# A change to a kernel

A Trainium2 kernel in raw Bass. Each change is traced through the code before it is run; then its result is given, and at the end why.

## The inputs

From the reference program:

~~~python
D_MODEL = 1024
BATCH = 1
SEQ = 256
DEPTH = 1
GRID_W = 64
WIN_H = 8
WIN_W = 16
NA_HEADS = 8
NA_HEAD_DIM = 64
NA_WIDTH = NA_HEADS * NA_HEAD_DIM
SG_GROUPS = 4
SG_GROUP_DIM = 128
SG_WIDTH = SG_GROUPS * SG_GROUP_DIM
SG_CHUNK = 128
IN_COLS = 3 * NA_WIDTH + 2 * SG_WIDTH + 2 * D_MODEL
PEER_HEADS = 8
PEER_N_KEYS = 128
PEER_N_EXPERTS = PEER_N_KEYS * PEER_N_KEYS
PEER_KEY_DIM = 256
PEER_HALF = PEER_KEY_DIM // 2
PEER_TOPK = 16
PEER_BLOCK = 128
DN_ALPHA = (2 * DEPTH) ** 0.25
DN_BETA = (8 * DEPTH) ** -0.25
LN_EPS = 1e-5
kernel_name = "hybrid_natten_sgu_peer_deepnorm"
_drawn_inputs = setup_inputs
def setup_inputs(seed: int = 0) -> dict:
    key = jax.random.key(seed)
    ks = jax.random.split(key, 20)
    f32 = jnp.float32
    nrm = lambda k, shp, sc: jax.random.normal(k, shp, f32) * sc
    L = DEPTH
    return {
        "x": nrm(ks[0], (BATCH, SEQ, D_MODEL), 1.0),
        "w_in": nrm(ks[1], (L, D_MODEL, IN_COLS), D_MODEL ** -0.5),
        "na_rpb": nrm(ks[2], (L, NA_HEADS, 2 * WIN_H - 1, 2 * WIN_W - 1), 0.1),
        "sg_norm_g": 1.0 + nrm(ks[3], (L, SG_WIDTH), 0.02),
        "sg_norm_b": nrm(ks[4], (L, SG_WIDTH), 0.02),
        "sg_spatial_w": nrm(ks[5], (L, SG_GROUPS, SG_CHUNK, SG_CHUNK), SG_CHUNK ** -0.5),
        "sg_spatial_b": 1.0 + nrm(ks[6], (L, SG_GROUPS, SG_CHUNK), 0.02),
        "w_branch_na": nrm(ks[7], (L, NA_WIDTH, D_MODEL), NA_WIDTH ** -0.5),
        "w_branch_sg": nrm(ks[8], (L, SG_WIDTH, D_MODEL), SG_WIDTH ** -0.5),
        "w_out": nrm(ks[9], (L, D_MODEL, D_MODEL), DN_BETA * D_MODEL ** -0.5),
        "ln1_g": 1.0 + nrm(ks[10], (L, D_MODEL), 0.02),
        "ln1_b": nrm(ks[11], (L, D_MODEL), 0.02),
        "peer_wq": nrm(ks[12], (L, D_MODEL, PEER_HEADS * PEER_KEY_DIM), D_MODEL ** -0.5),
        "peer_subkeys1": nrm(ks[13], (L, PEER_N_KEYS, PEER_HALF), PEER_HALF ** -0.5),
        "peer_subkeys2": nrm(ks[14], (L, PEER_N_KEYS, PEER_HALF), PEER_HALF ** -0.5),
        "peer_u": nrm(ks[15], (L, PEER_N_EXPERTS, D_MODEL), D_MODEL ** -0.5),
        "peer_v": nrm(ks[16], (L, PEER_N_EXPERTS, D_MODEL), DN_BETA),
        "ln2_g": 1.0 + nrm(ks[17], (L, D_MODEL), 0.02),
        "ln2_b": nrm(ks[18], (L, D_MODEL), 0.02),
    }
def setup_inputs(seed=0):
    import zlib
    import numpy as np
    out = dict(_drawn_inputs(seed))
    spreads = {}
    factors = {'na_rpb': 2.869,
     'sg_norm_g': 3.716,
     'sg_norm_b': 3.712,
     'sg_spatial_b': 3.512,
     'ln2_g': 2.87,
     'ln2_b': 2.903}
    for name, (base, spread) in spreads.items():
        noise = np.random.default_rng([zlib.crc32(name.encode()), seed]).standard_normal(out[name].shape)
        drawn = base * np.exp(spread * noise) if base else spread * noise
        out[name] = __import__('jax').numpy.asarray(drawn.astype(out[name].dtype))
    for name, factor in factors.items():
        out[name] = (out[name] * factor).astype(out[name].dtype)
    return out
~~~

## The kernel

This version passes the check below. Parts that the changes do not touch are left out, as marked.

~~~python
import math
import concourse.bass as bass
from concourse import mybir
F32 = mybir.dt.float32
F32R = mybir.dt.float32r
U32 = mybir.dt.uint32
ALU = mybir.AluOpType
ACT = mybir.ActivationFunctionType
AX_X = mybir.AxisListType.X
P = 128
D = 1024
T = 256
TB = T // P
KD = D // P
HEADS, DH = 8, 64
# ... lines 16 to 20 left out
KW = W5 // P
# ... lines 22 to 24 left out
TOPK = 16
# ... lines 26 to 33 left out
NPRE = 44
GROUP = 4
ROUNDS = (NB - NPRE) // GROUP
BODY = 4
AHEAD = 2
FILLS = 24
FILL_BLOCK = NB - FILLS
ZEROS = 512
STARTING = 15
# ... lines 43 to 49 stand in the diff
JOBS = []
for _c, _n in enumerate(CHUNKS):
    if _n in ("na", "sg"):
        JOBS += [(_n + "0", [2 * _c]), (_n + "1", [2 * _c + 1])]
    else:
        JOBS.append((_n, [2 * _c, 2 * _c + 1]))
JOB = {n: j for j, (n, _) in enumerate(JOBS)}
JOB_OF_HC = {h: j for j, (_, hs) in enumerate(JOBS) for h in hs}
LAST_HC = {j: hs[-1] for j, (_, hs) in enumerate(JOBS)}
# ... lines 59 to 65 stand in the diff
PICKS_AT = {HC["w1"]: [0, 1], HC["w1"] + 1: [2], HC["w2"] + 1: [3, 4], HC["w3"]: [5]}
ROUTE_AT = {HC["w2"]: 0, HC["w3"] + 1: 1}
PICKED = 6
BATCHES = ((0, 1, 0, 1), (1, 2, 0, 1), (0, 2, 1, 2), (0, 2, 2, 4), (0, 2, 4, 6), (0, 2, 6, 8))
# ... lines 70 to 84 left out
def splits_by(cost):
    return int((NPRE - 2) * cost / ALL_COST + 1e-6)
EXP_AFTER = [min(NPRE, 3 + splits_by(batch_costs(n) + pick_costs(6 * BATCHES[n][3]) - pick_costs(6 * BATCHES[n - 1][3])))
# ... lines 88 to 92 left out
def hybrid_block(nc, x, w_in, na_rpb, sg_norm_g, sg_norm_b, sg_spatial_w, sg_spatial_b, w_branch_na,
# ... lines 94 to 99 left out
    ident = sb("ident", [P, P], 0)
    iota = sb("iota", [P, P], 512)
    act_hi = sb("act_hi", [P, KD, T], 1 * K1, F32R)
    act_lo = sb("act_lo", [P, KD, T], 9 * K1, F32R)
    xres = sb("xres", [P, TB, D], 17 * K1)
    w_raw = sb("w_raw", [P, 2, 2 * KW * W5], 25 * K1)
    w_hi = sb("w_hi", [P, 2, KW, W5], 57 * K1, F32R)
    w_lo = sb("w_lo", [P, 2, KW, W5], 73 * K1, F32R)
    qT = sb("qT", [P, KW, T], 89 * K1)
    kT = sb("kT", [P, KW, T], 93 * K1)
# ... lines 110 to 152 left out
    uT_hi = sb("uT_hi", [P, 4, KD, P], 169 * K1, F32R)
    uT_lo = sb("uT_lo", [P, 4, KD, P], 185 * K1, F32R)
# ... lines 155 to 180 left out
    ln1bT = small[:, 96:104]
    ps = nc.psum_tensor("ps", [P, 8, 512], F32).__enter__()
    weights = nc.dram_tensor("expert_weights", (NB * P, T), F32)
    table = weights.ap()
# ... lines 185 to 196 stand in the diff
             "ysgT_lo_done", "merged_sum", "mrg_hi_done", "mrg_lo_done", "ln_var", "ln_std", "shift_ready", "first_normed", "second_normed", "x1T_done", "scaled", "x1_ready", "ln1T_in",
             "act_hi_done", "act_lo_done", "pq_first", "pqT_first", "key_scores", "sc_copied", "soft_in", "soft_exp", "route_done",
             "zero_set", "zeroed", "scattered0", "scattered1", "g_in0", "g_in1", "g_in2", "g_in3",
             "g_fill_in0", "g_fill_in1", "g_fill_in2", "g_fill_in3", "fill_hid", "fill_done",
             "u_in0", "u_in1", "u_in2", "u_in3", "v_in0", "v_in1", "v_in2", "v_in3", "u_read", "u_turned", "uT_hi_done", "uT_lo_done", "v_hi_done",
             "v_lo_done", "a_done", "act_done", "hid_done", "hid_m", "hid_h", "y_first", "y_half", "y_done", "out_ready",
# ... lines 203 to 211 left out
        def wait(self, n=None):
# ... lines 213 to 215 left out
    def chunk_source(n):
        if n in COL0:
            return w_in[0, :, COL0[n]:COL0[n] + W5].rearrange("(p k) n -> p k n", p=P)
        if n in ("na", "sg"):
            w = w_branch_na if n == "na" else w_branch_sg
            return w[0].rearrange("(k p) n -> p k n", p=P)
        c = int(n[1]) * W5
        if n[0] == "w":
            return peer_wq[0, :, c:c + W5].rearrange("(p k) n -> p k n", p=P)
        return w_out[0, :, c:c + W5].rearrange("(k p) n -> p k n", p=P)
    def half_source(hc):
        c = hc // 2
        raw = w_raw[:, c % 2, :]
        if CHUNKS[c] in ("na", "sg"):
            return raw.rearrange("p (k n) -> p k n", k=KW)[:, :, (hc % 2) * W5:(hc % 2 + 1) * W5]
        return raw.rearrange("p (k n) -> p k n", k=KD)[:, (hc % 2) * KW:(hc % 2 + 1) * KW, :]
# ... lines 232 to 234 left out
    def _(sp):
# ... lines 236 to 242 left out
        for c, n in enumerate(CHUNKS):
            if c >= 2:
                sp.wait_ge(s["w_lo_done"], 2 * (c - 1))
            dst = w_raw[:, c % 2, :].rearrange("p (k n) -> p k n", k=KW if n in ("na", "sg") else KD)
            if c == 0:
                sp.dma_start(dst[:, 0:KW // 2, :], chunk_source(n)[:, 0:KW // 2, :]).then_inc(s["w_first"], 16)
# ... lines 249 to 258 stand in the diff
            if c == 2:
                sp.dma_start(bsT, sg_spatial_b[0].rearrange("g p -> p g"),
                             allow_slow_non_contiguous=True).then_inc(s["bs_in"], 16)
                sp.dma_start(sgn_g[:], sg_norm_g[0:1, :].broadcast_to([P, W5])).then_inc(s["sgn_in"], 16)
# ... lines 263 to 265 left out
            if c == 5:
                sp.dma_start(ln1g[:], ln1_g[0:1, :].broadcast_to([P, D])).then_inc(s["ln1_in"], 16)
                sp.dma_start(ln1b[:], ln1_b[0:1, :].broadcast_to([P, D])).then_inc(s["ln1_in"], 16)
                sp.dma_start(ln1gT, ln1_g[0].rearrange("(p k) -> p k", k=KD)).then_inc(s["ln1T_in"], 16)
                sp.dma_start(ln1bT, ln1_b[0].rearrange("(p k) -> p k", k=KD)).then_inc(s["ln1T_in"], 16)
        def load_u(b, slot):
            sp.dma_start(u_raw[:, slot, :], u_dram[bass.ds(b * P, P), :]).then_inc(s[f"u_in{slot}"], 16)
        def load_u_squares(b, slot):
            rows = u_dram[bass.ds(b * P, P), :].rearrange("(c i) (a m) -> a i c m", c=NQ, a=NQ)
            for a in range(NQ):
                sp.dma_start(u_raw[a * Q:(a + 1) * Q, slot, :].rearrange("p (c m) -> p c m", c=NQ), rows[a]) \
                    .then_inc(s[f"u_in{slot}"], 16)
        def load_v(b, slot):
            sp.dma_start(v_raw[:, slot, :], v_dram[bass.ds(b * P, P), :]).then_inc(s[f"v_in{slot}"], 16)
        def load_g_second(b, slot):
            sp.dma_start(g_in[:, slot, P:T], table[bass.ds(b * P, P), P:T]).then_inc(s[f"g_in{slot}"], 16)
# ... lines 282 to 285 left out
        def load_g(b, slot):
            sp.dma_start(g_in[:, slot, :], table[bass.ds(b * P, P), :]).then_inc(s[f"g_in{slot}"], 16)
        sp.wait_ge(s["mrg_lo_done"], 2)
        for n in range(2):
            load_u(block_of(n), n)
        for n in range(2, NPRE):
            sp.wait_ge(s["u_read"], n - 1)
            load_u(block_of(n), n % 2)
        sp.wait_ge(s["u_read"], NPRE - 1)
        load_u(block_of(NPRE), 0)
        sp.wait_ge(s["u_read"], NPRE)
        for k in range(1, GROUP):
            load_u_squares(block_of(NPRE + k), k)
        with sp.Fori(0, ROUNDS - 1) as i:
            sp.wait_ge(s["u_read"], i + (NPRE + 1))
            load_u(GROUP * i + block_of(NPRE + GROUP), 0)
            for k in range(1, GROUP):
                sp.wait_ge(s["u_turned"], (GROUP - 1) * i + k)
                load_u_squares(GROUP * i + block_of(NPRE + GROUP + k), k)
        sp.wait_ge(s["scattered0"], 16 * SLOTS)
        sp.wait_ge(s["u_read"], NPRE + ROUNDS)
# ... lines 307 to 344 left out
        for n, (b, c, w) in enumerate(OUT_PARTS):
            sp.wait_ge(s["out_ready"], n + 1)
            sp.dma_start(out[0, b * P:(b + 1) * P, c:c + w], xres[:, b, c:c + w]).then_inc(s["stored"], 16)
        sp.wait_ge(s["stored"], 16 * len(OUT_PARTS))
    @block.gpsimd
    def _(pool):
        pool.memset(ident[:], 0.0).then_inc(s["pool_done"], 1)
# ... lines 352 to 372 left out
        pool.wait_ge(s["w_in1"], 16)
# ... lines 374 to 399 left out
        for t, h, k0, k1 in ORDER:
            for n, (t0, t1, h0, h1) in enumerate(BATCHES):
                if h == h0 and t == t0 and k0 == 0:
                    pool.wait_ge(s["route_done"], n + 1)
            if h and k0 == 0:
                pool.wait_ge(s[f"scattered{t}"], 16 * TOPK * h)
            for k in range(h * TOPK + k0, h * TOPK + k1):
                pool.indirect_dma_start(
                    out=table_cells, out_offset=bass.IndirectOffsetOnAxis(ap=cell[:, t, k:k + 1], axis=0),
                    in_=gw[:, t, k:k + 1], in_offset=None, compute_op=ALU.add) \
# ... lines 410 to 420 stand in the diff
            act.wait_ge(s["tp_done"], 6)
            act.activation(skT[:].rearrange("p a b -> p (a b)"), ps[:, 5, 0:2 * P], ACT.Copy) \
                .then_inc(s["tp_copied"], 1)
        def free_acc(ins, j):
            ins.then_inc(s[f"acc_free{j % 2}"], 1)
        def evacuate(j):
            name = JOBS[j][0]
            a = acc(j)
            act.wait_ge(s["w_used"], LAST_HC[j] + 1)
            if name in ("q", "k", "v"):
                dst = {"q": qT, "k": kT, "v": v_sb}[name]
                free_acc(act.activation(dst[:].rearrange("p a b -> p (a b)"), a, ACT.Copy), j)
            elif name[0] == "g":
                i = j - JOB["ga0"]
                dst = gates[:, 4 * i:4 * i + 4, :].rearrange("p a b -> p (a b)")
                free_acc(act.activation(dst, a, ACT.Tanh, scale=0.5), j)
            elif name in ("sv", "su"):
                dst = sv_sb if name == "sv" else su_sb
                free_acc(act.activation(dst[:].rearrange("p a b -> p (a b)"), a, ACT.Gelu_apprx_tanh), j)
            elif name in ("w0", "w1", "w2", "w3"):
# ... lines 441 to 444 left out
                free_acc(act.activation(pqT[:, i % 2, m0:KW].rearrange("p a b -> p (a b)"), a[:, m0 * T:KW * T],
                                        ACT.Copy), j)
        def attention_exp(h):
            act.wait_ge(s["max_done"], h + 1)
            for b in range(TB):
                act.activation(prob[:, h % 2, b, :], prob[:, h % 2, b, :], ACT.Exp,
                               bias=rmax[:, 2 * (h % 2) + b:2 * (h % 2) + b + 1],
                               accum_out=rsum[:, 2 * (h % 2) + b:2 * (h % 2) + b + 1]).then_inc(s["exp_done"], 1)
        def copy_probT(h):
# ... lines 454 to 456 left out
            act.activation(probT[:, h % 2].rearrange("p a b -> p (a b)"), ps[:, 5, :], ACT.Copy) \
                .then_inc(s["probT_copied"], 1)
        def yna_split(pair):
            act.wait_ge(s["pv_done"], 2 * pair + 2)
            act.activation(yna_hi[:, pair, :], ps[:, 6, 0:T], ACT.Copy).then_inc(s["yna_hi_done"], 1)
        def ysg_split(b):
            act.wait_ge(s["ysgT_done"], b + 1)
            act.activation(ysgT_hi[:, 2 * b:2 * b + 2, :].rearrange("p a b -> p (a b)"), ps[:, 7, :],
                           ACT.Copy).then_inc(s["ysgT_hi_done"], 1)
# ... lines 466 to 469 left out
        def first_query():
            act.wait_ge(s["pq_first"], 1)
            act.activation(pqT[:, 0, 0:2].rearrange("p a b -> p (a b)"), acc(JOB["w0"])[:, 0:2 * T], ACT.Copy) \
                .then_inc(s["pqT_first"], 1)
        def copy_scores(h0, h1):
            act.wait_ge(s["key_scores"], h1)
            act.activation(sc[:, h0:h1].rearrange("p a b c d -> p (a b c d)"),
                           ps[:, 4 + h0 % 2:5 + (h1 - 1) % 2, :].rearrange("p a b -> p (a b)"),
                           ACT.Copy).then_inc(s["sc_copied"], 1)
        def round_uT(read, banks, dst):
            act.wait_ge(s["u_read"], read + 1)
            act.activation(dst.rearrange("p a b -> p (a b)"), ps[:, banks:banks + 2, :].rearrange("p a b -> p (a b)"),
                           ACT.Copy).then_inc(s["uT_hi_done"], 1)
# ... lines 483 to 487 left out
        for hc in range(NHC + 2):
            if hc < NHC:
                c = hc // 2
                if hc == 0:
# ... lines 492 to 505 stand in the diff
            if ROUTE_AT.get(hc) == 0:
                route_exp(0)
            for j in range(len(JOBS)):
                if LAST_HC[j] == hc - 1 and not JOBS[j][0].startswith(("na", "sg", "o")):
                    evacuate(j)
# ... lines 511 to 518 stand in the diff
                yna_split((h - 4) // 2)
            if hc == HC["sv"] + 2:
                sqrt_var(0, TB)
            for b in range(2):
                if hc == YSGT0 + 2 * b + 1:
                    ysg_split(b)
            if hc in (HC["na"] + 2, HC["na"] + 3):
                i = hc - HC["na"] - 2
                act.wait_ge(s["merged_sum"], i + 1)
                act.activation(mrg_hi[:, 4 * i:4 * i + 4, :].rearrange("p a b -> p (a b)"),
                               gates[:, 4 * i:4 * i + 4, :].rearrange("p a b -> p (a b)"), ACT.Copy,
# ... lines 530 to 534 left out
            if hc == HC["w0"]:
                sqrt_var(1, TB)
                act.wait_ge(s["shift_ready"], 1)
                act.activation(xres[:, 1, :], xres[:, 1, :], ACT.Identity, bias=shift, scale=rstd[:, 1:2]) \
                    .then_inc(s["second_normed"], 1)
                act.wait_ge(s["ln1T_in"], 32)
                for k in range(KD):
                    act.wait_ge(s["tp_done"], 6 + k // 2 + 1)
                    act.activation(x1T[:, k, :], ps[:, 4 + k // 2, k % 2 * T:(k % 2 + 1) * T], ACT.Identity,
                                   bias=ln1bT[:, k:k + 1], scale=ln1gT[:, k:k + 1]).then_inc(s["x1T_done"], 1)
            if HC["w0"] + 3 <= hc and (hc - HC["w0"] - 3) % 2 == 0 and (hc - HC["w0"] - 3) // 2 < 4:
                i = (hc - HC["w0"] - 3) // 2
# ... lines 547 to 549 left out
        def gelu(n, bank, b):
            act.wait_ge(s["a_done"], n + 1)
            act.activation(H[:, bass.ds(b * T, T)], ps[:, bank, 0:T], ACT.Gelu_apprx_tanh) \
                .then_inc(s["act_done"], 1)
        def round_turned(turned, banks, slot):
            act.wait_ge(s["u_turned"], turned)
            act.activation(uT_hi[:, slot].rearrange("p a b -> p (a b)"),
                           ps[:, banks:banks + 2, :].rearrange("p a b -> p (a b)"),
                           ACT.Copy).then_inc(s["uT_hi_done"], 1)
        for n in range(NPRE):
            if n + 2 <= NPRE:
                round_uT(n + 2, 6 - 4 * (n % 2), uT_hi[:, (n + 2) % 4])
                for batch, after in enumerate(EXP_AFTER, EARLY):
                    if after == n + 2:
                        route_exp(batch)
            else:
                round_turned(1, turned_into(0, 1), 1)
            gelu(n, n % 2, block_of(n))
        def main_step(i, k, tail):
            if k < 2:
                round_turned((GROUP - 1) * i + (k + 2), turned_into(0, k + 2), k + 2)
            elif not tail:
                if k == 2:
                    round_uT(i + (NPRE + 1), 6, uT_hi[:, 0])
                else:
# ... lines 575 to 577 left out
            gelu(GROUP * i + (NPRE + k), 4 + k % 2, GROUP * i + block_of(NPRE + k))
        def round_v(m, k, landed):
            act.wait_ge(s[f"v_in{k}"], landed)
            for d in range(2):
                act.activation(v_hi[:, k, d * 512:(d + 1) * 512], v_raw[:, k, d * 512:(d + 1) * 512],
                               ACT.Copy).then_inc(s["v_hi_done"], 1)
# ... lines 584 to 594 left out
                round_v(BODY * i + k, k, 16 * i + (16 * (FILLS // GROUP) + 16))
        for t in range(TB):
            act.wait_ge(s["ln_var"], 2 * TB + t + 1)
            act.activation(rstd[:, t:t + 1], mv[:, 2 * t + 1:2 * t + 2], ACT.Sqrt, bias=eps).then_inc(s["ln_std"], 1)
# ... lines 599 to 610 stand in the diff
            ch.wait()
            for t in range(TB):
                dve.bn_aggr(mv[:, 2 * t:2 * t + 2], stats[:, 12 * t:12 * t + 6 * parts]).then_inc(s["ln_var"], 1)
        def normed(n, src, g, b, dst, done, gb_in, parts):
            dve.wait_ge(gb_in, 32)
            dve.wait_ge(s["ln_var"], TB * (n + 1))
            for t in range(TB):
                ch.step(dve.scalar_tensor_tensor(dst[:, t, :], src[:, t, :], mv[:, 2 * t:2 * t + 1], g[:],
                                                 ALU.subtract, ALU.mult))
# ... lines 620 to 623 left out
                for _, c, w in [p for p in parts if p[0] == t]:
                    dve.scalar_tensor_tensor(dst[:, t, c:c + w], dst[:, t, c:c + w], rstd[:, t:t + 1], b[:, c:c + w],
                                             ALU.mult, ALU.add).then_inc(done, 1)
        def logits(h):
# ... lines 628 to 631 left out
            dve.scalar_tensor_tensor(prob[:, h % 2], ps[:, 4, :].rearrange("p (b k) -> p b k", b=TB), DH ** -0.5,
# ... lines 633 to 647 left out
        def yna_split(pair):
            dve.wait_ge(s["yna_hi_done"], pair + 1)
            dve.tensor_tensor(yna_lo[:, pair, :], ps[:, 6, 0:T], yna_hi[:, pair, :].bitcast(F32),
                              ALU.subtract).then_inc(s["yna_lo_done"], 1)
        def gate_spatial(b):
            dve.wait_ge(s["bs_in"], 16)
            dve.wait_ge(s["acc_free%d" % (JOB["su"] % 2)], JOB["su"] // 2 + 1)
            dve.wait_ge(s["mix_done"], b + 1)
            for g in range(GROUPS):
                dve.scalar_tensor_tensor(ysg[:, b, g * P:(g + 1) * P], ps[:, 7, g * P:(g + 1) * P],
                                         bsT[:, g:g + 1], su_sb[:, b, g * P:(g + 1) * P],
                                         ALU.add, ALU.mult).then_inc(s["ysg_done"], 1)
        def ysg_split(b):
            dve.wait_ge(s["ysgT_hi_done"], b + 1)
            hi = ysgT_hi[:, 2 * b:2 * b + 2, :].rearrange("p a b -> p (a b)").bitcast(F32)
            dve.tensor_tensor(ysgT_lo[:, 2 * b:2 * b + 2, :].rearrange("p a b -> p (a b)"),
                              ps[:, 7, :], hi, ALU.subtract).then_inc(s["ysgT_lo_done"], 1)
        def merge(j):
            name = JOBS[j][0]
            dve.wait_ge(s["w_used"], LAST_HC[j] + 1)
# ... lines 668 to 670 left out
            if name[:2] == "sg":
                dve.wait_ge(s[f"acc_free{(JOB['gb1']) % 2}"], JOB["gb1"] // 2 + 1)
                dve.wait_ge(s[f"acc_free{(JOB['gb0']) % 2}"], JOB["gb0"] // 2 + 1)
                dve.scalar_tensor_tensor(gb, gb, 1.0, acc(j), ALU.add, ALU.mult) \
                    .then_inc(s[f"acc_free{j % 2}"], 1)
            else:
                dve.scalar_tensor_tensor(ga, ga, 1.0, acc(j), ALU.add, ALU.mult) \
                    .then_inc(s[f"acc_free{j % 2}"], 1)
                dve.wait_ge(s[f"acc_free{j % 2}"], j // 2 + 1)
                dve.tensor_tensor(ga, ga, gb, ALU.add).then_inc(s["merged_sum"], 1)
        def rest_merged(i):
            dve.wait_ge(s["mrg_hi_done"], i + 1)
            hi = mrg_hi[:, 4 * i:4 * i + 4, :].rearrange("p a b -> p (a b)").bitcast(F32)
            dve.scalar_tensor_tensor(mrg_lo[:, 4 * i:4 * i + 4, :].rearrange("p a b -> p (a b)"),
                                     gates[:, 4 * i:4 * i + 4, :].rearrange("p a b -> p (a b)"), 0.5, hi,
                                     ALU.mult, ALU.subtract).then_inc(s["mrg_lo_done"], 1)
        def residual(i):
            j = JOB["o0"] + i
            for t in range(TB):
                if i == 1 and t == 0:
                    dve.wait_ge(s["o1_first"], 1)
                else:
                    dve.wait_ge(s["w_used"], LAST_HC[j] + 1)
                cols = xres[:, t, i * W5:(i + 1) * W5]
                ins = dve.scalar_tensor_tensor(cols, cols, ALPHA, acc(j)[:, t * W5:(t + 1) * W5], ALU.mult, ALU.add)
                if t == 0:
                    ins.then_inc(s["residual"], 1)
                    dve.wait_ge(s["residual"], i + 1)
                else:
                    ins.then_inc(s[f"acc_free{j % 2}"], 1)
                    dve.wait_ge(s[f"acc_free{j % 2}"], j // 2 + 1)
                row_stats(xres, t, i)
        def complete_rows(t):
            if t == 0:
                dve.wait_ge(s["ln1_in"], 32)
                dve.wait_ge(s["second_normed"], 1)
                dve.wait_ge(s["tp_done"], 10)
            dve.tensor_tensor(xres[:, t, :], xres[:, t, :], ln1g[:], ALU.mult).then_inc(s["scaled"], 1)
            dve.wait_ge(s["scaled"], t + 1)
            dve.tensor_tensor(xres[:, t, :], xres[:, t, :], ln1b[:], ALU.add).then_inc(s["x1_ready"], 1)
# ... lines 711 to 719 left out
        def pick(n):
# ... lines 721 to 724 left out
            else:
                ch.wait()
                c = cand[:, t, :]
                first, second = topv[:, t, h, 0, :], topv[:, t, h, 1, :]
# ... lines 729 to 744 left out
        def route(batch, spent):
# ... lines 746 to 748 left out
            ks = slice(hs.start * TOPK, hs.stop * TOPK)
# ... lines 750 to 753 left out
            dve.tensor_tensor(g4, cv[:, ts, hs, :], best, ALU.subtract).then_inc(s["soft_in"], 1)
# ... lines 755 to 766 left out
            rows, columns = (chalff[:, f, ts, hs, :].rearrange("p t h k -> p t (h k)") for f in range(2))
# ... lines 768 to 770 left out
            ch.step(dve.tensor_tensor(columns, columns, beyond, ALU.add))
            ch.step(dve.tensor_scalar(rows, rows, 1.0, 0.0, ALU.subtract, ALU.max))
            ch.wait()
            for t in range(t0, t1):
                for f, dst in enumerate((e1f, e2f)):
# ... lines 776 to 787 left out
                    ch.step(dve.tensor_reduce(dst[:, t, ks], same, AX_X, ALU.add))
                    spent = pre_split(spent, step)
            ch.wait()
            ch.step(dve.scalar_tensor_tensor(ids[:, ts, ks], e1f[:, ts, ks], float(NK), e2f[:, ts, ks], ALU.mult, ALU.add))
            ch.wait()
            for t in range(t0, t1):
                ch.step(dve.tensor_scalar(cell[:, t, ks], ids[:, t, ks], float(T), column[:, t:t + 1],
# ... lines 795 to 805 left out
            return pre_split(spent, step)
        for hc in range(NHC + 2):
            if hc < NHC:
                if hc == 0:
# ... lines 810 to 817 stand in the diff
            if hc in (HC["na"] + 2, HC["na"] + 3):
                rest_merged(hc - HC["na"] - 2)
            for j in range(len(JOBS)):
                if LAST_HC[j] == hc - 1:
                    if JOBS[j][0].startswith(("na", "sg")):
                        merge(j)
                    elif JOBS[j][0].startswith("o"):
                        residual(j - JOB["o0"])
            h = hc - ATT0 - 1
            if 0 <= h < HEADS:
                logits(h)
            if 0 <= h - 1 < HEADS:
                normalise(h - 1)
            if h - 4 >= 1 and (h - 4) % 2 == 1 and h - 4 < HEADS:
                yna_split((h - 4) // 2)
            if hc == HC["sv"] + 2:
                dve.wait_ge(s["acc_free%d" % (JOB["sv"] % 2)], JOB["sv"] // 2 + 1)
# ... lines 835 to 837 left out
            if hc == HC["sv"] + 3:
# ... lines 839 to 844 left out
            if hc == HC["w0"]:
# ... lines 846 to 851 left out
                dve.tensor_scalar(xres[:, 0, :], xres[:, 0, :], mv[:, 0:1], rstd[:, 0:1], ALU.subtract,
                                  ALU.mult).then_inc(s["first_normed"], 1)
                for g in range(4):
                    hi = act_hi[:, 2 * g:2 * g + 2, :]
                    dve.wait_ge(s["x1T_done"], 2 * g + 2)
                    dve.tensor_copy(hi, x1T[:, 2 * g:2 * g + 2, :]).then_inc(s["act_hi_done"], 1)
                    dve.wait_ge(s["act_hi_done"], 4 + g + 1)
                    dve.tensor_tensor(act_lo[:, 2 * g:2 * g + 2, :], x1T[:, 2 * g:2 * g + 2, :], hi.bitcast(F32),
                                      ALU.subtract).then_inc(s["act_lo_done"], 1)
# ... lines 861 to 863 left out
            if HC["w0"] < hc <= HC["w0"] + TB:
                complete_rows(hc - HC["w0"] - 1)
# ... lines 866 to 873 left out
                pick(n)
                spent = pre_split(spent, PICK_COST[n % 3])
            spent = route(batch, spent)
        def turn(n, r, slot, landed):
# ... lines 878 to 887 stand in the diff
                before = 8 * NPRE if k == 1 else 0
                turn(n + k, 0, k, 16 * NQ * i + (before + 16 * NQ))
                if k == 1:
                    rest_uT(n, 6, 0)
# ... lines 892 to 900 left out
        dve.wait_ge(s["act_done"], NB)
# ... lines 902 to 904 left out
        def rest_v(m, slot):
            for d in range(2):
                dve.wait_ge(s["v_hi_done"], 2 * m + d + 1)
                dve.tensor_tensor(v_lo[:, slot, d * 512:(d + 1) * 512], v_raw[:, slot, d * 512:(d + 1) * 512],
                                  v_hi[:, slot, d * 512:(d + 1) * 512].bitcast(F32),
                                  ALU.subtract).then_inc(s["v_lo_done"], 1)
        def hidden(m, b, place, landed, head, second):
            c = P if second else 0
            slot = place
# ... lines 914 to 919 left out
            dve.tensor_copy(hid_hi[:, slot, c:T], cells).then_inc(s["hid_h"], 1)
            dve.wait_ge(s["hid_h"], m + 1)
            dve.tensor_tensor(hid_lo[:, slot, c:T], cells, hid_hi[:, slot, c:T].bitcast(F32),
                              ALU.subtract).then_inc(s["hid_done"], 1)
# ... lines 924 to 929 left out
        dve.wait_ge(s["act_done"], NPRE // 2 + BODY)
# ... lines 931 to 934 left out
        dve.wait_ge(s["act_done"], NB)
# ... lines 936 to 940 left out
        def second_residual(t, c, w):
            cols = xres[:, t, c:c + w]
            ch.step(dve.scalar_tensor_tensor(cols, cols, ALPHA, ps[:, 2 * t:2 * t + 2, :].rearrange("p a b -> p (a b)")[:, c:c + w],
                                             ALU.mult, ALU.add))
            ch.wait()
            for q in range(c // 512, (c + w) // 512):
                row_stats(xres, t, q)
# ... lines 948 to 950 left out
        def centre(t):
            dve.wait_ge(s["ln_var"], 2 * TB + t + 1)
            ch.step(dve.scalar_tensor_tensor(xres[:, t, :], xres[:, t, :], mv[:, 2 * t:2 * t + 1], ln2g[:],
                                             ALU.subtract, ALU.mult))
        def scale(t):
# ... lines 956 to 958 left out
            for _, c, w in [p for p in OUT_PARTS if p[0] == t]:
                dve.scalar_tensor_tensor(xres[:, t, c:c + w], xres[:, t, c:c + w], rstd[:, t:t + 1], ln2b[:, c:c + w],
# ... lines 961 to 976 left out
    def _(pe):
        pe.wait_ge(s["ident_ready"], 3)
        def columns(ap, k):
            return ap.rearrange("p (c k) -> p c k", k=KD)[:, :, k]
        def transpose_rows(ready, wait_free):
            for t, g in ((t, g) for t in range(TB) for g in range(4)):
                if g == 0:
                    if t == 0:
                        wait_free()
                    pe.wait_ge(*ready[t])
                for k in range(2):
                    ins = pe.transpose(ps[:, 4 + g, k * T + t * P:k * T + (t + 1) * P],
                                       columns(xres[:, t, :], 2 * g + k), ident[:])
                if t == TB - 1:
                    ins.then_inc(s["tp_done"], 1)
        def keep_busy(turns):
# ... lines 993 to 1001 stand in the diff
            ins.then_inc(s["tp_done"], 1)
            pe.wait_ge(s["sk_in"], 32)
            for f in range(2):
                ins = pe.transpose(ps[:, 5, f * P:(f + 1) * P], sk_raw[:, f, :], ident[:])
# ... lines 1006 to 1011 stand in the diff
                pe.wait_ge(s["logit_done"], h)
            p0 = DH * (h % 2)
            for b in range(TB):
                ins = pe.matmul(ps[:, 4, b * T:(b + 1) * T], qT[p0:p0 + DH, h // 2, b * P:(b + 1) * P],
                                kT[p0:p0 + DH, h // 2, :], start=True, stop=True)
            ins.then_inc(s["score_done"], 1)
        def transpose_probs(h):
# ... lines 1019 to 1021 left out
            for kb in range(TB):
                for b in range(TB):
                    ins = pe.transpose(ps[:, 5, kb * T + b * P:kb * T + (b + 1) * P],
                                       prob[:, h % 2, b, kb * P:(kb + 1) * P], ident[:])
            ins.then_inc(s["probT_done"], 1)
        def times_v(h):
            pe.wait_ge(s["probT_copied"], h + 1)
            pe.wait_ge(s["acc_free0"], 2)
# ... lines 1030 to 1032 left out
            for kb in range(TB):
                ins = pe.matmul(ps[p0:p0 + DH, 6, 0:T], v_sb[:, kb, h * DH:(h + 1) * DH], probT[:, h % 2, kb, :],
                                start=(kb == 0), stop=(kb == TB - 1))
            ins.then_inc(s["pv_done"], 1)
        def mix(b):
# ... lines 1038 to 1040 left out
            for g in range(GROUPS):
                ins = pe.matmul(ps[:, 7, g * P:(g + 1) * P], wsT[:, g, :], sv_sb[:, b, g * P:(g + 1) * P],
                                start=True, stop=True)
            ins.then_inc(s["mix_done"], 1)
        def transpose_ysg(b2):
# ... lines 1046 to 1048 left out
            for k in range(2):
                for t in range(TB):
                    g = 2 * b2 + k
                    ins = pe.transpose(ps[:, 7, k * T + t * P:k * T + (t + 1) * P],
                                       ysg[:, t, g * P:(g + 1) * P], ident[:])
            ins.then_inc(s["ysgT_done"], 1)
        def key_scores(h):
            i = h // 2
            j = JOB["w0"] + i
            if h == 0:
                pe.wait_ge(s["pqT_first"], 1)
                pe.wait_ge(s["act_lo_done"], 8)
            elif h % 2 == 0 or h == 1:
                pe.wait_ge(s[f"acc_free{j % 2}"], j // 2 + 1)
                if h > 1:
                    pe.wait_ge(s["sc_copied"], i + 1)
            for t in range(TB):
                for f in range(2):
                    c = (t * 2 + f) * NK
                    ins = pe.matmul(ps[:, 4 + h % 2, c:c + NK], pqT[:, i % 2, 2 * (h % 2) + f, t * P:(t + 1) * P],
                                    skT[:, f, :], start=True, stop=True)
            ins.then_inc(s["key_scores"], 1)
        def transpose_u(landed, slot, banks):
            pe.wait_ge(s[f"u_in{slot}"], landed)
            for k in range(KD):
                ins = pe.transpose(ps[:, banks + k // 4, (k % 4) * P:(k % 4 + 1) * P],
                                   columns(u_raw[:, slot, :], k), ident[:])
            ins.then_inc(s["u_read"], 1)
        for hc in range(NHC + 2):
            if hc == NHC - 1:
                pe.wait_ge(s["act_lo_done"], 8)
                transpose_u(16, 0, 6)
                pe.wait_ge(s[f"acc_free{JOB['w2'] % 2}"], JOB["w2"] // 2 + 1)
                transpose_u(16, 1, 2)
            if hc < NHC:
                j = JOB_OF_HC[hc]
                name, hcs = JOBS[j]
                first = hc == hcs[0]
                if first and j >= 2:
                    pe.wait_ge(s[f"acc_free{j % 2}"], j // 2)
                if name in ("na0", "sg0"):
                    n = {"na0": ("yna_lo_done", HEADS // 2), "sg0": ("ysgT_lo_done", 2)}[name]
                    pe.wait_ge(s[n[0]], n[1])
                if name == "o0" and first:
# ... lines 1093 to 1103 stand in the diff
                if name in ("sg0", "sg1"):
                    a_hi, a_lo = ysgT_hi, ysgT_lo
                k0 = KW * hcs.index(hc)
                natural = name in ("v", "sv", "su", "o0", "o1")
# ... lines 1108 to 1118 stand in the diff
                        for part in range(3):
                            ah = (a_hi, a_lo, a_hi)[part]
                            wh = (w_hi, w_hi, w_lo)[part]
                            if natural:
                                dst = a[:, m * W5:(m + 1) * W5]
                                l = ah[:, k0 + k, m * P:(m + 1) * P]
                                r = wh[:, slot, k, :]
                                opens = first and k == 0 and part == 0
                            else:
                                dst = a[:, m * T:(m + 1) * T]
                                l = wh[:, slot, k, m * P:(m + 1) * P]
                                r = ah[:, k0 + k, :]
                                opens = first and k == 0 and part == 0 and m % 2 == 0
                            ins = pe.matmul(dst, l, r, start=opens, stop=(hc == hcs[-1] and k == KW - 1 and part == 2),
                                            skip_group_check=True)
                    if name == "o1" and hc == hcs[-1] and m == 0:
                        ins.then_inc(s["o1_first"], 1)
                    if name == "w0" and hc == hcs[-1] and m == 1:
                        ins.then_inc(s["pq_first"], 1)
                    if name == "w0" and hc == hcs[-1] and m == 2:
                        key_scores(0)
                    if name == "w1" and first and m == 1:
                        key_scores(1)
                ins.then_inc(s["w_used"], 1)
            if hc == 1:
                transpose_constants()
            h = hc - ATT0
            if 0 <= h < HEADS:
                scores(h)
            if 0 <= h - 2 < HEADS:
                transpose_probs(h - 2)
            if 0 <= h - 4 < HEADS:
# ... lines 1151 to 1156 left out
            if hc == HC["o1"] + 1:
                def free_banks():
                    pe.wait_ge(s["ysgT_lo_done"], 2)
                    pe.wait_ge(s["yna_lo_done"], HEADS // 2)
                    pe.wait_ge(s["probT_copied"], HEADS)
                    keep_busy(NORMING)
                transpose_rows([(s["first_normed"], 1), (s["second_normed"], 1)], free_banks)
            if hc >= HC["w0"] + 4 and (hc - HC["w0"]) % 2 == 0:
                for h in range(hc - HC["w0"] - 2, hc - HC["w0"]):
                    key_scores(h)
        def expert_inputs(slot, bank):
            for k in range(KD):
                for part in range(3):
                    ins = pe.matmul(ps[:, bank, 0:T], (uT_hi, uT_hi, uT_lo)[part][:, slot, k, :],
                                    (act_hi, act_lo, act_hi)[part][:, k, :],
                                    start=(k == 0 and part == 0), stop=(k == KD - 1 and part == 2))
            ins.then_inc(s["a_done"], 1)
        def pre_four(i, head, last):
            for k in range(4):
                n = 4 * i + k
                pe.wait_ge(s["uT_lo_done"], n + 1)
                if not (last and k == 3):
                    transpose_u(32 * i + 16 * ((k + 2) // 2 + 1), k % 2, 6 - 4 * (k % 2))
                if not (head and k < 2):
                    pe.wait_ge(s["act_done"], n - 1)
                expert_inputs(k, k % 2)
        pre_four(0, True, False)
        with pe.Fori(1, NPRE // 4 - 1) as i:
            pre_four(i, False, False)
        pre_four(NPRE // 4 - 1, False, True)
        def main_four(i, last):
            for k in range(GROUP):
                n = GROUP * i + (NPRE + k)
                pe.wait_ge(s["uT_lo_done"], n + 1)
                pe.wait_ge(s["act_done"], n - 1)
                expert_inputs(k, 4 + k % 2)
                if k == 1 and not last:
                    transpose_u(16 * i + (8 * NPRE + 32), 0, 6)
# ... lines 1195 to 1197 left out
        def fill(i, opens=False):
            for k in range(GROUP):
                pe.wait_ge(s["fill_hid"], GROUP * i + (k + 1))
                pe.wait_ge(s[f"v_in{k}"], 16 * i + 16)
                for d in range(2):
                    ins = pe.matmul(ps[:, d, :], g_fill[:, k, :], v_raw[:, k, d * 512:(d + 1) * 512],
# ... lines 1204 to 1208 left out
        def expert_outputs(m, k, t, opens=False, closes=False, halves=(0, 1)):
            for part in range(3):
                h = (hid_hi, hid_lo, hid_hi)[part][:, k, t * P:(t + 1) * P]
                v = (v_hi, v_hi, v_lo)[part]
                for d in halves:
                    ins = pe.matmul(ps[:, 2 * t + d, :], h, v[:, k, d * 512:(d + 1) * 512],
# ... lines 1215 to 1270 left out
~~~

## The check

Each version is built for the chip and then run in the instruction-level simulator with its race detector on. The run must end, and the outputs must be finite and agree with the reference within bounds. A version can fail by a data race, a semaphore race, a deadlock, NaN or inf, wrong values, a read of memory that it has not written, or a refusal by the build. The simulator fills memory that was never written with NaN and refuses most reads of bytes that still belong to an earlier tile. The race detector takes semaphore waits and drains, with what follows from them, as order. Queue order serves between TensorE's matmuls and transposes, except in the row-tile case below; on another engine it does not order a compute instruction's write after an earlier compute instruction's read, whatever the distance. It also counts as data races, when nothing orders them, two engines on one PSUM bank and 32-partition quadrant, reads included; two matmuls from different row tiles of one tiling mode into one bank and quadrant; and two Pool instructions in which different Q7 cores both read or both write the same 16 partitions, the cores being counted from each operand's start partition. A wait on an engine's compute instruction covers its earlier compute instructions. Most reads of SBUF or PSUM bytes last written under another tensor's name are refused, padding included.

## Change 1, to the kernel above

~~~diff
--- before.py
+++ after.py
@@ -43,7 +43,7 @@
 NORMING = 30
 ZERO_DMAS = 16
 ZERO_AT = {c: 2 if c in (7, 9, 11, 13) else 1 for c in range(4, 16)}
-CHUNKS = ["q", "k", "v", "sv", "su", "ga0", "ga1", "gb0", "gb1", "sg", "na", "o0", "o1", "w0", "w1", "w2", "w3"]
+CHUNKS = ["v", "q", "k", "sv", "su", "ga0", "ga1", "gb0", "gb1", "sg", "na", "o0", "o1", "w0", "w1", "w2", "w3"]
 COL0 = {"q": 0, "k": W5, "v": 2 * W5, "su": 3 * W5, "sv": 4 * W5,
         "ga0": 5 * W5, "ga1": 6 * W5, "gb0": 7 * W5, "gb1": 8 * W5}
 NHC = 2 * len(CHUNKS)
@@ -59,7 +59,7 @@
 HC = {n: 2 * c for c, n in enumerate(CHUNKS)}
 BIAS_HEADS = ((0, 2), (2, 5), (5, HEADS))
 BIAS_RUN = (ROWS - 1) * RPB_W + GRID_W
-ATT0 = HC["v"] + 2
+ATT0 = HC["k"] + 2
 MIX0 = HC["sv"] + 5
 YSGT0 = MIX0 + 3
 OUT_PARTS = [(0, 0, D), (1, 0, D // 2), (1, D // 2, D // 2)]
@@ -185,12 +185,16 @@
     table_cells = table.rearrange("e t -> (e t)").unsqueeze(1)
     def block_of(n):
         return NB - NPRE // 2 + n if n < NPRE // 2 else n - NPRE // 2
+    def turned_inputs(half, t):
+        return ps[:, 4 + 2 * t + half, :].rearrange("p (k q) -> p k q", q=P)
+    def inputs_of(dst, half, t):
+        return dst[:, 4 * half:4 * half + 4, t * P:(t + 1) * P]
     def turned_into(r, slot):
         return 6 if slot == 0 else (2, 0)[(r + slot + 1) % 2]
     def acc(j):
         return ps[:, 2 * (j % 2):2 * (j % 2) + 2, :].rearrange("p a b -> p (a b)")
     names = ["x_in0", "x_in1", "rpb_in0", "rpb_in1", "rpb_in2", "ws_in", "bs_in", "sgn_in", "ln1_in", "sk_in", "ln2_in",
-             "w_first", "w_second", "w_hi_first", "w_lo_first", "w_in0", "w_in1", "w_hi_done", "w_lo_done", "w_used", "o1_first", "residual", "acc_free0", "acc_free1",
+             "w_first", "w_second", "w_third", "c1_first", "w_hi_first", "w_lo_first", "w_hi_third", "w_lo_third", "w_in0", "w_in1", "w_hi_done", "w_lo_done", "w_used", "o1_first", "residual", "acc_free0", "acc_free1",
              "pool_done", "mask_done", "ident_ready", "tp_done", "tp_copied", "score_done", "logit_done",
              "max_done", "exp_done", "prob_ready", "probT_done", "probT_copied", "pv_done", "yna_hi_done",
              "yna_lo_done", "mix_done", "sgln_done", "ysg_done", "ysgT_done", "ysgT_hi_done",
@@ -249,10 +253,15 @@
                 for t in range(TB):
                     sp.dma_start(xres[:, t, :], x[0, t * P:(t + 1) * P, :]).then_inc(s[f"x_in{t}"], 16)
                 sp.dma_start(dst[:, KW // 2:KW, :], chunk_source(n)[:, KW // 2:KW, :]).then_inc(s["w_second"], 16)
-                sp.dma_start(dst[:, KW:KD, :], chunk_source(n)[:, KW:KD, :]).then_inc(s["w_in0"], 16)
+                k6 = KW + KW // 2
+                sp.dma_start(dst[:, KW:k6, :], chunk_source(n)[:, KW:k6, :]).then_inc(s["w_third"], 16)
+                sp.dma_start(dst[:, k6:KD, :], chunk_source(n)[:, k6:KD, :]).then_inc(s["w_in0"], 16)
+            elif c == 1:
+                sp.dma_start(dst[:, 0:KW, :], chunk_source(n)[:, 0:KW, :]).then_inc(s["c1_first"], 16)
+                sp.dma_start(dst[:, KW:KD, :], chunk_source(n)[:, KW:KD, :]).then_inc(s["w_in1"], 16)
             else:
                 sp.dma_start(dst, chunk_source(n)).then_inc(s[f"w_in{c % 2}"], 16)
-            if c == 0:
+            if c == 1:
                 sp.dma_start(ws_raw[:], sg_spatial_w[0].rearrange("g p q -> p g q")).then_inc(s["ws_in"], 16)
                 sp.dma_start(sk_raw[:, 0, :], peer_subkeys1[0]).then_inc(s["sk_in"], 16)
                 sp.dma_start(sk_raw[:, 1, :], peer_subkeys2[0]).then_inc(s["sk_in"], 16)
@@ -410,11 +419,10 @@
                     .then_inc(s[f"scattered{t}"], 16)
     @block.scalar
     def _(act):
-        def split_act(n, first_tp):
-            for g in range(4):
-                act.wait_ge(s["tp_done"], first_tp + g + 1)
-                act.activation(act_hi[:, 2 * g:2 * g + 2, :].rearrange("p a b -> p (a b)"), ps[:, 4 + g, :],
-                               ACT.Copy).then_inc(s["act_hi_done"], 1)
+        def round_inputs(half):
+            for t in range(TB):
+                act.wait_ge(s["tp_done"], 2 * t + half + 1)
+                act.activation(inputs_of(act_hi, half, t), turned_inputs(half, t), ACT.Copy).then_inc(s["act_hi_done"], 1)
         def copy_constants():
             act.wait_ge(s["tp_done"], 5)
             act.activation(wsT[:].rearrange("p a b -> p (a b)"), ps[:, 4, :], ACT.Copy).then_inc(s["tp_copied"], 1)
@@ -492,14 +500,24 @@
                     act.wait_ge(s["w_first"], 16)
                     act.activation(w_hi[:, 0, 0:KW // 2], half_source(0)[:, 0:KW // 2], ACT.Copy) \
                         .then_inc(s["w_hi_first"], 1)
-                    split_act(0, 0)
+                    round_inputs(0)
                     act.wait_ge(s["w_second"], 16)
+                elif hc == 1:
+                    round_inputs(1)
+                    act.wait_ge(s["w_third"], 16)
+                    act.activation(w_hi[:, 1, 0:KW // 2], half_source(1)[:, 0:KW // 2], ACT.Copy) \
+                        .then_inc(s["w_hi_third"], 1)
+                    act.wait_ge(s["w_in0"], 16)
+                elif hc == 2:
+                    act.wait_ge(s["c1_first"], 16)
                 else:
                     act.wait_ge(s[f"w_in{c % 2}"], 16 * (c // 2 + 1))
                 if hc >= 2:
                     act.wait_ge(s["w_used"], hc - 1)
-                k0 = 0 if hc else KW // 2
+                k0 = KW // 2 if hc < 2 else 0
                 act.activation(w_hi[:, hc % 2, k0:KW], half_source(hc)[:, k0:KW], ACT.Copy).then_inc(s["w_hi_done"], 1)
+            if 0 <= hc - ATT0 - 2 < HEADS:
+                attention_exp(hc - ATT0 - 2)
             if hc == HC["w1"]:
                 first_query()
                 copy_scores(0, 1)
@@ -511,8 +529,6 @@
             if hc == 3:
                 copy_constants()
             h = hc - ATT0 - 1
-            if 0 <= h < HEADS:
-                attention_exp(h)
             if 0 <= h - 2 < HEADS:
                 copy_probT(h - 2)
             if h - 4 >= 1 and (h - 4) % 2 == 1 and h - 4 < HEADS:
@@ -599,12 +615,11 @@
     @block.vector
     def _(dve):
         ch = Chain(dve, s["dve"])
-        def split_act(first_tp, first_hi):
-            for g in range(4):
-                dve.wait_ge(s["act_hi_done"], first_hi + g + 1)
-                dst = act_lo[:, 2 * g:2 * g + 2, :].rearrange("p a b -> p (a b)")
-                hi = act_hi[:, 2 * g:2 * g + 2, :].rearrange("p a b -> p (a b)").bitcast(F32)
-                dve.tensor_tensor(dst, ps[:, 4 + g, :], hi, ALU.subtract).then_inc(s["act_lo_done"], 1)
+        def rest_of_inputs(half):
+            for t in range(TB):
+                dve.wait_ge(s["act_hi_done"], 2 * half + t + 1)
+                dve.tensor_tensor(inputs_of(act_lo, half, t), turned_inputs(half, t),
+                                  inputs_of(act_hi, half, t).bitcast(F32), ALU.subtract).then_inc(s["act_lo_done"], 1)
         def row_stats(src, t, q):
             ch.step(dve.bn_stats(stats[:, 12 * t + 6 * q:12 * t + 6 * q + 6], src[:, t, 512 * q:512 * q + 512]))
         def means_and_variances(parts):
@@ -810,8 +825,13 @@
                     dve.wait_ge(s["w_hi_first"], 1)
                     dve.tensor_tensor(w_lo[:, 0, 0:KW // 2], half_source(0)[:, 0:KW // 2],
                                       w_hi[:, 0, 0:KW // 2].bitcast(F32), ALU.subtract).then_inc(s["w_lo_first"], 1)
-                    split_act(0, 0)
-                k0 = 0 if hc else KW // 2
+                    rest_of_inputs(0)
+                if hc == 1:
+                    rest_of_inputs(1)
+                    dve.wait_ge(s["w_hi_third"], 1)
+                    dve.tensor_tensor(w_lo[:, 1, 0:KW // 2], half_source(1)[:, 0:KW // 2],
+                                      w_hi[:, 1, 0:KW // 2].bitcast(F32), ALU.subtract).then_inc(s["w_lo_third"], 1)
+                k0 = KW // 2 if hc < 2 else 0
                 dve.wait_ge(s["w_hi_done"], hc + 1)
                 dve.tensor_tensor(w_lo[:, hc % 2, k0:KW], half_source(hc)[:, k0:KW], w_hi[:, hc % 2, k0:KW].bitcast(F32),
                                   ALU.subtract).then_inc(s["w_lo_done"], 1)
@@ -878,10 +898,9 @@
             banks = turned_into(r, slot)
             dve.wait_ge(s[f"u_in{slot}"], landed)
             dve.wait_ge(s["uT_lo_done"], n - (1 if slot == 3 or (r, slot) == (0, 1) else 3 if slot == 0 else 2))
-            if (r, slot) == (0, 2):
-                dve.wait_ge(s["act_done"], n - 2)
             dve.transpose(free(ps[:, banks, :], (Q, NQ), (P, KD), (1, Q)),
                           u_raw[:, slot, :].rearrange("p (c j k) -> p c k j", c=NQ, k=KD)).then_inc(s["u_turned"], 1)
+        dve.wait_ge(s[f"acc_free{JOB['w3'] % 2}"], JOB["w3"] // 2 + 1)
         with dve.Fori(0, ROUNDS) as i:
             n = GROUP * i + NPRE
             for k in range(1, GROUP):
@@ -993,9 +1012,14 @@
             for _ in range(turns):
                 pe.transpose(ps[:, 7, 3 * P:4 * P], ident[:], ident[:])
         keep_busy(STARTING)
-        transpose_rows([(s[f"x_in{t}"], 16) for t in range(TB)], lambda: None)
+        for t in range(TB):
+            pe.wait_ge(s[f"x_in{t}"], 16)
+            for half in range(2):
+                for k in range(4):
+                    ins = pe.transpose(turned_inputs(half, t)[:, k], columns(xres[:, t, :], 4 * half + k), ident[:])
+                ins.then_inc(s["tp_done"], 1)
         def transpose_constants():
-            pe.wait_ge(s["act_lo_done"], 2)
+            pe.wait_ge(s["act_lo_done"], 4)
             pe.wait_ge(s["ws_in"], 16)
             for g in range(GROUPS):
                 ins = pe.transpose(ps[:, 4, g * P:(g + 1) * P], ws_raw[:, g, :], ident[:])
@@ -1006,6 +1030,7 @@
             ins.then_inc(s["tp_done"], 1)
         def scores(h):
             pe.wait_ge(s["acc_free1"], 1)
+            pe.wait_ge(s["acc_free0"], 2)
             if h == 0:
                 pe.wait_ge(s["tp_copied"], 2)
             else:
@@ -1093,11 +1118,9 @@
                     pe.wait_ge(s["mrg_lo_done"], 1)
                 if name == "o0" and not first:
                     pe.wait_ge(s["mrg_lo_done"], 2)
-                if name == "q":
-                    pe.wait_ge(s["act_lo_done"], 1 if first else 4)
                 if name == "w0" and not first:
                     pe.wait_ge(s["act_lo_done"], 8)
-                if hc:
+                if hc >= 2:
                     pe.wait_ge(s["w_lo_done"], hc + 1)
                 a_hi, a_lo = {"n": (yna_hi, yna_lo), "s": (act_hi, act_lo), "o": (mrg_hi, mrg_lo)} \
                     .get(name[0], (act_hi, act_lo))
@@ -1108,11 +1131,15 @@
                 a = acc(j)
                 slot = hc % 2
                 columns_of = range(TB if natural else 4)
-                for m, ks in [(m, range(KW)) for m in columns_of] if hc not in (0, HC["w0"]) else \
+                for m, ks in [(m, range(KW)) for m in columns_of] if hc not in (0, 1, HC["w0"]) else \
                         [(m, range(k, k + KW // 2)) for k in (0, KW // 2) for m in columns_of]:
-                    if hc == 0 and m == 0:
-                        pe.wait_ge(s["w_lo_first" if ks.start == 0 else "w_lo_done"], 1)
-                        pe.wait_ge(s["act_lo_done"], 1 + ks.start // 2)
+                    if hc < 2 and m == 0:
+                        if ks.start:
+                            pe.wait_ge(s["w_lo_done"], hc + 1)
+                        else:
+                            pe.wait_ge(s["w_lo_third" if hc else "w_lo_first"], 1)
+                    if hc < 2 and ks.start == 0:
+                        pe.wait_ge(s["act_lo_done"], 2 * hc + m + 1)
                     if hc == HC["w0"] and m == 0:
                         pe.wait_ge(s["act_lo_done"], 5 + ks.start // 2)
                     for k in ks:
~~~

### Trace

1. The diff, in order.
- CHUNKS: v, q, k replace q, k, v; ATT0 becomes HC["k"]+2.
- turned_inputs names bank 4+2t+half. inputs_of names [P, 4, 128] slices of act_hi or act_lo. New semaphores are w_third, c1_first, w_hi_third, w_lo_third.
- SP: chunk 0's second half is split at k=6; chunk 1 is loaded in two; ws_raw and the first key loads move to c==1.
- ACT: split_act becomes round_inputs(half); hc 1 is split in two; attention_exp runs one hc later.
- DVE: rest_of_inputs and w_lo_third appear. turn loses its act_done wait, and an acc_free wait on w3 goes before the round loop.
- PE: input transposes run per t and half; transpose_constants waits for 4; scores gains acc_free0>=2; the waits for hc 0 and 1 change.

2. Jobs. v=0 (banks 0,1), q=1 (2,3), k=2 (0,1); later jobs keep their indices. ATT0 is HC["k"]+2 = 6, as HC["v"]+2 was. scores(0) needs q and k evacuated: acc_free1>=1 is q, and acc_free0>=2 is v then k. Evacuation of k is in ACT's hc 6 and needs w_used>=6, which comes before PE's scores(0), so no cycle forms. times_v waits for acc_free0>=2, which includes v.

3. Input transposes. PE increments tp_done as t0h0=1, t0h1=2, t1h0=3, t1h1=4. round_inputs waits for 2t+half+1: 1 and 3 for half 0, then 2 and 4 for half 1. ACT's act_hi_done order is h0t0, h0t1, h1t0, h1t1, and DVE waits for 2*half+t+1 before reading the same bank. The banks are 4, 6, 5, 7, each read only after PE's increment. Both counts still end at 4, so the later thresholds of 5 to 8 stand, as does tp_done 5, 6 and 7 to 10.

4. First matmuls. v is natural, so m is t. At hc 0, m=0 waits for act_lo_done>=1 and m=1 for 2. At hc 1 the values are 3 and 4. Those cover act_lo for k 0..3 and then k 4..7, and act_hi through DVE's own wait. Weights: hc 0 uses w_lo_first, then w_lo_done>=1; hc 1 uses w_lo_third, then w_lo_done>=2. `opens` is true only at k==0, part 0, once per bank m, so the second pass over ks accumulates. The removed q wait is covered by PE having already waited for 4.

5. Weight loads. half_source(1)[:, 0:2] is k 4..5, which w_third loads; k 6..7 is w_in0. hc 2 reads chunk 1's k 0..3 after c1_first>=16; hc 3 falls to the else branch, w_in1>=16. Each of these semaphores has one DMA in flight. Chunk 2 overwrites raw slot 0 after w_lo_done>=2, which follows both hc 1 pieces on DVE, and DVE waited for ACT's reads. ws_in and sk_in are issued with no wait in front, so transpose_constants can proceed; its banks 4 and 5 were released by act_lo_done>=4. What follows pool's w_in1 wait is left out, though that count still reaches 16.

6. attention_exp(h) now runs at hc = h+8 instead of h+7. Is there a cycle? DVE runs normalise(h) at hc h+8, after its w_lo, and ACT needs only w_hi(h+8) first, with w_used>=h+7. At h=0, ACT's hc 8 needs PE's hc 6 matmuls, which wait for nothing from exp(0). PE's transpose_probs(0) is at hc 8, after its matmuls, and copy_probT(0) is in ACT's hc 9, after exp(0). At h=7 the call falls at hc 15, inside the loop. prob and rmax are rewritten by logits(h+2) at DVE's hc h+9, after normalise(h). No deadlock shows here.

7. Now turn. The removed lines were `if (r, slot) == (0, 2): dve.wait_ge(s["act_done"], n - 2)`. In round i=0, k=2, n is 46, so the wait was act_done>=44, that is gelu(43). The target is turned_into(0, 2) = (2, 0)[3 % 2] = 0, and 1024 columns fill banks 0 and 1. Who used those banks last? expert_inputs(k, k % 2) with n=42 wrote bank 0 and with n=43 wrote bank 1; ACT's gelu(n, n % 2) reads them.

8. Does the new wait replace it? w3 is job 18, so the wait is acc_free0>=10. It covers the evacuation of w3, which is long before the 44 pre-experts. It says nothing of gelu(42) or gelu(43).

9. Other waits in front of turn(46). Its u_in2 load was issued after u_read>=44; PE raises that in pre step n=41, ahead of expert_inputs(41). uT_lo_done>=44 is DVE's own count. Between turn(45) and turn(46), rest_uT(44) draws on ACT's rounding that makes uT_hi_done 45, at ACT's n=42 before gelu(42). None reaches expert_inputs(43) or gelu(43).

10. Could a line before the loop cover it? ACT at n=43 runs round_turned(1, ...), which waits for u_turned>=1, and only then gelu(43). u_turned>=1 comes from turn(45), inside the loop. So no wait before the loop can cover gelu(43) without deadlock. Lines 892 to 900 are left out; a rest of slot 1 there would wait for uT_hi_done 46, which ACT posts before gelu(43), so even that would leave bank 1 open.

11. So DVE's turn(46) may write bank 1 while PE accumulates expert 43 there or ACT reads it. The Trainium skill's PSUM page says that two engines on one bank and quadrant collide, with no arbitration. Here both touch the same bytes as well. In rounds i>=1 banks 0 and 1 belong to slot 2 alone, expert_inputs being in 4 and 5, so only the first round is exposed.

12. Weighing. The front-end reorder, the split loads and the later exp hold up on the printed lines. The removed act_done wait leaves an unordered DVE write against PE's write and ACT's read of bank 1, which a detector based on waits should report. Wrong values could follow, but the race would be met first. The remaining doubt is the left-out tail of the round loop.

Verdict before the run: it fails with a data race (chance of passing: 8 in 100).

### Result

The version failed with a data race.

~~~text
PsumBankConflict: PSUM bank conflict (core 0): DVE WRITE(ps) and the earlier PE WRITE(ps) both use PSUM bank 0, partitions 0-31, and nothing orders them: the earlier instruction is PE instruction #2979 and engine DVE is only synchronized with PE instructions through #2955.
Prior Instruction I-6078 :  PE Matmult out=[dt.float32@ps_set:[[4096, 128], [1, 256]]] in=[dt.float32r@act_hi_51_set+1792:[[2048, 128], [1, 256]], dt.float32r@uT_lo_103_set+2944:[[4096, 128], [1, 128]]] start_tensor_calc=False stop_tensor_calc=True tile_size=(128, 128) tile_position=(0, 0)  update:S[a_done]++1
Current Instruction I-3455 : DVE StreamTranspose wait:S[uT_lo_done]>=R[DVE_tmp_3443] out=[dt.float32@ps_set:[[4096, 128], [32, 4], [128, 8], [1, 32]]] in=[dt.float32@u_raw_101_set+2048:[[4096, 128], [256, 4], [1, 8], [8, 32]]]  update:S[u_turned]++1
~~~

## Trying a fix

Steps 7 to 9 found this. The PE write of bank 0 raising `a_done` reads slot 2 (+2944): expert 42, 24 matmuls past #2955. The DVE transpose reads slot 2 (+2048): `turn(46)`. The repair can supply `act_done` at 44, covering banks 0 and 1.

~~~diff
--- before.py
+++ after.py
@@ -899,4 +899,6 @@
             dve.wait_ge(s[f"u_in{slot}"], landed)
             dve.wait_ge(s["uT_lo_done"], n - (1 if slot == 3 or (r, slot) == (0, 1) else 3 if slot == 0 else 2))
+            if (r, slot) == (0, 2):
+                dve.wait_ge(s["act_done"], n - 2)
             dve.transpose(free(ps[:, banks, :], (Q, NQ), (P, KD), (1, Q)),
                           u_raw[:, slot, :].rearrange("p (c j k) -> p c k j", c=NQ, k=KD)).then_inc(s["u_turned"], 1)
~~~

At n=46 the wait for 44 holds DVE until `gelu(43)` has read bank 1, after `gelu(42)` read bank 0; each gelu follows its expert's `a_done`. No cycle arises: `gelu(43)` needs only `turn(45)`, issued earlier on DVE. Slots 1 and 3 use banks 2 and 3, so they need no such wait. The front end ran before the reported conflict, leaving mainly wrong values or a later fault in left-out lines as risks. Chance of passing: 92 in 100.

The patched version passed the check.

The pass confirms that ordering `turn(46)` after gelu(43) removes the conflict; bank 1 had no report, and nothing was run on a chip. The forecast's "needs only `turn(45)`" is false: `gelu(43)` also waits for `a_done` 44, and expert 43, which posts it, waits for `uT_lo_done` 44. DVE posts that count before the round loop, so there is still no cycle. The patch cures the fault but gives up one removal. From round 1 on, the restored wait orders more than banks 0 and 1 need, and the `acc_free0` wait stays, redundant.

## Why change 1 failed

The rule is in the message and the Trainium skill's PSUM page: two engines on one bank and quadrant need order. Before the change, the removed `act_done` wait gave it in round 0, through gelu(43).

A chip could be harmed too (not run): by the PSUM page a collision is not arbitrated, and DVE can overwrite sums before the GELU reads them.

The trace in hindsight. The prediction was right. Steps 7 to 9 decided it. Steps 9 to 11 dwell on expert 43 and bank 1; the reported pair is expert 42 in bank 0, which steps 7 and 8 also name as uncovered. Step 10 left open whether the unseen lines 892 to 900 wait for `uT_hi_done` 46, which would have ordered gelu(42); the message shows that no such order stood before the reported transpose. The result does not test steps 2 to 6 separately, but the patched version keeps those edits and passes.

To carry over. When a wait inside a loop's first trip is replaced by one before the loop, find the last user of every PSUM bank that trip writes and check that the new wait, or another that stays, orders that very use before the write, and not only an earlier phase's use of the banks.
